# A change to a kernel

A Trainium2 kernel in raw Bass. Each change is traced through the code before it is run; then its result is given, and at the end why.

## The inputs

From the reference program:

~~~python
D_MODEL = 2048
BATCH = 1
SEQ = 256
DEPTH = 2
CHUNK = 64
N_MIXERS = 2
Q_BLOCK = 128
MLA_HEADS = 16
QK_NOPE = 128
QK_ROPE = 64
V_HEAD = 128
Q_LORA = 512
KV_LORA = 512
ROPE_THETA = 10000.0
MLA_QK = QK_NOPE + QK_ROPE
MLA_WIDTH = MLA_HEADS * V_HEAD
MLA_IN = Q_LORA + KV_LORA + QK_ROPE + MLA_WIDTH
ML_HEADS = 8
ML_QK = 128
ML_V = 256
ML_QK_WIDTH = ML_HEADS * ML_QK
ML_WIDTH = ML_HEADS * ML_V
CONV_W = 4
ML_IN = 2 * ML_QK_WIDTH + 2 * ML_WIDTH + 2 * ML_HEADS + ML_WIDTH
ALPHA = (2 * DEPTH) ** 0.25
BETA = (8 * DEPTH) ** -0.25
EPS = 1e-6
DEPTH_2 = 1
HEAD_DIM = 128
N_HEADS_A = D_MODEL // 256
N_KV_A = max(1, N_HEADS_A // 4)
N_HEADS_B = D_MODEL // 256
GRID_W = 64
NA_ROWS = 8
NA_COLS = 16
ROPE_AXIS_DIM = HEAD_DIM // 2
D_FF = -(-(8 * D_MODEL) // (3 * 256)) * 256
NORM_EPS = 1e-6
D_IN = sum(IN_SPLITS)
_drawn_inputs = setup_inputs
def setup_inputs(seed=0):
    out = dict(first_inputs(seed))
    for name, value in second_inputs(seed + 1).items():
        if name != "x":
            out[name + "_2"] = value
    return out
def setup_inputs(seed=0):
    import zlib
    import numpy as np
    out = dict(_drawn_inputs(seed))
    spreads = {}
    factors = {'mla_q_norm': 8.0,
     'mla_kv_norm': 8.0,
     'ml_conv_b': 8.0,
     'ml_head_norm': 8.0,
     'b_ada_2': 3.21,
     'norm1_w_2': 8.0,
     'q_norm_w_2': 8.0,
     'k_norm_w_2': 8.0,
     'nat_rpb_2': 8.0,
     'norm2_w_2': 3.644}
    for name, (base, spread) in spreads.items():
        noise = np.random.default_rng([zlib.crc32(name.encode()), seed]).standard_normal(out[name].shape)
        drawn = base * np.exp(spread * noise) if base else spread * noise
        out[name] = __import__('jax').numpy.asarray(drawn.astype(out[name].dtype))
    for name, factor in factors.items():
        out[name] = (out[name] * factor).astype(out[name].dtype)
    return out
~~~

## The kernel

This version passes the check below. Parts that the changes do not touch are left out, as marked.

~~~python
from contextlib import ExitStack
import concourse.bass as bass
from concourse import mybir
import numpy as np
ALU = mybir.AluOpType
ACT = mybir.ActivationFunctionType
AX_X = mybir.AxisListType.X
F32 = mybir.dt.float32
F32R = mybir.dt.float32r
I32 = mybir.dt.int32
P = 128
SEQ = 256
TOK = SEQ // P
D = 2048
KD = D // P
COLS = 1024
HALF = 512
RING = 4
# ... lines 19 to 26 left out
N_A, N_KV, HD = 8, 2, 128
GRID_W, NA_COLS, REL_R, REL_C = 64, 16, 6, 31
# ... lines 29 to 33 left out
for _name, _n in (("q_norm", 4), ("kv_norm", 4), ("ln_w0", 16), ("ln_b0", 16), ("head_norm", 16), ("conv_w", 64),
                  ("conv_b", 16), ("norm1", 16), ("norm2", 16), ("c", 16)):
# ... lines 36 to 38 left out
for _name, _n in (("ident", 128), ("inv_freq", 32), ("causal", 256), ("window", 64), ("toeplitz", 191),
                  ("cos", 128), ("sin", 128), ("select", 1024)):
# ... lines 41 to 56 left out
B_VB = B_KB + 16
B_MERGE = B_VB + 16
B_WO = B_MERGE + 96
B_FFN = B_WO + 32
B_DOWN = B_FFN + 16 * FFN_PASSES
TURN_PLAN = (
    "c:dve z0:act kr:act krt@0:act z1@1:act cT:split8 krT:act qn0@1:act qn1:act qr:act kn0:dve kn1:act qrT:dve "
    "v0:act v1:act mo0@1:dve mo1:dve "
# ... lines 65 to 71 stand in the diff
LAST_IN_GROUP = {}
FREED = {}
SPLIT_BASE = {}
_total = {"act": 0, "dve": 0, "split": 0, "taps": 0, "product": 0}
_group, _last = 1, {0: None, 1: None}
for _entry in TURN_PLAN:
    _name, _who = _entry.split(":")
    _name, _, _at = _name.partition("@")
# ... lines 80 to 90 left out
for _n, _name in enumerate(("mv0", "mv1", "mo_0", "mo_1", "mz0", "mz1")):
    LAST_BLOCK[_name] = B_VOZ + 16 * (_n + 1)
for _name, _end in (("ga0", 16), ("ga1", 32), ("gb0", 48), ("gb1", 64), ("oa0", 72), ("ob0", 80), ("oa1", 88),
                    ("ob1", 96)):
    LAST_BLOCK[_name] = B_MERGE + _end
for _p in range(FFN_PASSES):
    LAST_BLOCK[f"ffn{_p}"] = B_FFN + 16 * (_p + 1)
BANKS_BEFORE = {_name: 4 * _n for _n, _name in enumerate(
    ("cT", "x1Ta", "x1Tb", "yTa", "yTb", "hTa", "hTb", "mTa", "mTb", "h2Ta", "h2Tb"))}
TURN_COUNT = {}
for _name in GROUP:
    if _name not in LAST_BLOCK and _name not in BANKS_BEFORE:
# ... lines 103 to 114 stand in the diff
    K = 1024
    BASE = 16512
    with ExitStack() as ctx:
        def at(name, kb, shape, dt=F32):
            return nc.alloc_sbuf_tensor_at(name, shape, dt, offset=BASE + int(kb * K))
        def sem(name):
            return ctx.enter_context(nc.semaphore(name))
        raw = at("raw", 0, [P, RING, COLS])
        hi = at("hi", 16, [P, RING, COLS], F32R)
        lo = at("lo", 32, [P, RING, COLS], F32R)
        XH = at("XH", 48, [P, KD, SEQ], F32R)
        XL = at("XL", 64, [P, KD, SEQ], F32R)
        X = at("X", 80, [P, TOK, D])
# ... lines 128 to 162 left out
        qa_tok = at("qa_tok", 128, [P, TOK, N_A, HD])
        yaL = at("yaL", 128, [P, N_A, SEQ], F32R)
        g_row = at("g_row", 136, [P, D])
        qaT = at("qaT", 144, [P, N_A, SEQ])
        yaH = at("yaH", 144, [P, N_A, SEQ], F32R)
        qbT = at("qbT", 152, [P, N_A, SEQ])
        ybH = at("ybH", 152, [P, N_A, SEQ], F32R)
# ... lines 170 to 183 stand in the diff
        xsq = at("xsq", 64, [P, 2 * TOK, COLS])
        g2_row = at("g2_row", 96, [P, D])
        final_row = at("final_row", 56, [P, D])
        tmp = at("tmp", 200, [P, COLS])
        ident = at("ident", 204, [P, P])
# ... lines 189 to 200 left out
        nmax2 = at("nmax2", 206.96875, [P, 32])
        rsum2 = at("rsum2", 207.09375, [P, 32])
        rinv2 = at("rinv2", 207.21875, [P, 32])
# ... lines 204 to 235 left out
        ps = ctx.enter_context(nc.psum_tensor("ps", [P, 8 * HALF], F32))
        w_landed = [sem(f"w_landed{i}") for i in range(RING)]
        hi_ready, lo_ready = sem("hi_ready"), sem("lo_ready")
        block_done = sem("block_done")
        tiles_turned = sem("tiles_turned")
        turn_done = sem("turn_done")
        tile_split = sem("tile_split")
        taps_done = sem("taps_done")
        product_done = sem("product_done")
        freed_sem = {"act": sem("act_freed"), "dve": sem("dve_freed"), "split": tile_split, "taps": taps_done,
                     "product": product_done}
        ada_landed = [sem(f"ada_landed{i}") for i in range(RING)]
        ada_used = sem("ada_used")
        acc_zero = sem("acc_zero")
        bias_landed = [sem(f"bias_landed{i}") for i in range(4)]
        s_dve, s_act = sem("s_dve"), sem("s_act")
        events = {}
        def ev(name):
            if name not in events:
                events[name] = sem("e_" + name)
            return events[name]
# ... lines 257 to 265 stand in the diff
            o = PACK[name][0] + k
            return pk[:, o:o + 1]
        def complete(name):
# ... lines 269 to 273 left out
        def T(name, tok, w=COLS):
            g = grp(name) + tok * 2 * HALF
            return ps[:, g:g + w]
        def landed(n, j):
            two = max(0, min(n + 1, B_DOWN) - B_FFN)
            two = (two + RING - 1 - j) // RING if two > 0 else 0
            return 16 * (n // RING + 1 + two)
# ... lines 281 to 285 left out
        flat = "p a b -> p (a b)"
        block = ctx.enter_context(nc.Block())
        @block.sync
        def _(sp):
            def rows(w, k):
                return w[bass.ds(k * P, P), :] if not isinstance(k, int) else w[k * P:(k + 1) * P, :]
            def stream(n0, nb, source):
# ... lines 293 to 300 left out
                with sp.Fori(first, nb // RING) as g:
                    for j in range(RING):
                        dst, src = source(RING * g + j, j)
                        sp.wait_ge(lo_ready, n0 + RING * g + j - RING + 1)
# ... lines 305 to 369 left out
        def _(pool):
# ... lines 371 to 449 left out
        def _(act):
            own = [0]
            def link(ins):
                own[0] += 1
                ins.then_inc(s_act, 1)
                act.wait_ge(s_act, own[0])
            def hi_block(n, j, count):
                act.wait_ge(w_landed[j], count)
                if not isinstance(n, int) or n >= RING:
                    act.wait_ge(block_done, n - RING + 1)
                nc.scalar.copy(hi[:, j, :], raw[:, j, :]).then_inc(hi_ready, 1)
            def first4(n0):
                for j in range(RING):
                    hi_block(n0 + j, j, landed(n0 + j, j))
# ... lines 464 to 468 left out
            def rest(n0, nb, g0=1):
                c0 = landed(n0, 0)
                with act.Fori(g0, nb // RING) as g:
                    for j in range(RING):
                        hi_block(RING * g + (n0 + j), j, 16 * g + c0)
            def rest_blocks(n0, b0, b1, before=lambda b: None):
                for b in range(b0, b1):
                    before(b)
                    hi_block(n0 + b, b % RING, landed(n0 + b, b % RING))
# ... lines 478 to 482 left out
            def each_tok(name, dst, func=None, scale=1.0, width=COLS, src=lambda ap: ap):
                turn(name)
                for tok in range(TOK):
                    if func is not None:
                        ins = nc.scalar.activation(dst(tok), src(T(name, tok, width)), func)
                    elif scale != 1.0:
                        ins = nc.scalar.mul(dst(tok), src(T(name, tok, width)), scale)
                    else:
                        ins = nc.scalar.copy(dst(tok), src(T(name, tok, width)))
                ins.then_inc(freed_sem["act"], 1)
# ... lines 493 to 511 left out
            def half_squares(q, event, scratch):
                for tok in range(TOK):
                    act.wait_ge(ev(event), 2 * q + tok + 1)
                    nc.scalar.activation(scratch(tok, q), X[:, tok, q * COLS:(q + 1) * COLS], ACT.Square,
                                         accum_out=ss[:, 2 * q + tok:2 * q + tok + 1]).then_inc(ev("x_squares"), 1)
            def rms_tile(n, squares):
                act.wait_ge(ev("x_squares"), squares)
                act.wait_ge(ev("rms"), n)
                nc.scalar.mul(h_norm[:, 1, :], X[:, 1, :], ry[:, 1:2]).then_inc(ev("h_normed"), 1)
            def attention(S, units, pr, prT, nm, rs, keys, H):
                for i in range(units + 6):
# ... lines 523 to 529 stand in the diff
                        nc.scalar.copy(prT[:, u % 2, 0:nk], ps[:, b:b + nk]).then_inc(S["copied"], 1)
                    if i < units:
                        u = i
                        nk = keys(u)
# ... lines 534 to 545 stand in the diff
                if q == 0:
                    first4(B_C)
            act.wait_ge(ev("pack"), 16)
            nc.scalar.activation(c_act[:, :], pk[:, PACK["c"][0]:PACK["c"][0] + 16], ACT.Silu).then_inc(ev("c_act"), 1)
# ... lines 550 to 555 left out
            for i in range(4):
                if i >= 2:
                    act.wait_ge(ev("c_squares"), i - 1)
                nc.scalar.activation(tmp[:, (i % 2) * HALF:(i % 2 + 1) * HALF], ps[:, g + i * HALF:g + (i + 1) * HALF],
                                     ACT.Square, accum_out=ss[:, i:i + 1]).then_inc(ev("c_squares"), 1)
            act.wait_ge(ev("small1"), 16)
            nc.scalar.copy(small_hi[:, :, :], small_raw[:, :, :]).then_inc(ev("small_hi"), 1)
# ... lines 563 to 566 left out
            nc.scalar.copy(krf[:, :], ps[0:ROPE, grp("kr"):grp("kr") + SEQ]).then_inc(freed_sem["act"], 1)
# ... lines 568 to 599 left out
            nc.scalar.activation(X[:, 1, :], X[:, 1, :], ACT.Identity, scale=ry[:, 1:2], bias=shift_col[:, :]) \
              .then_inc(ev("normed"), 1)
            operand_full(("x1Ta", "x1Tb"), "x1_full", lambda k: col("ln_w0", k), lambda k: col("ln_b0", k))
            rest(B_CONV, 16)
            def conv_before(q):
                g = grp(("mlq", "mlk")[q])
                def do(b):
                    for k in range(2 * (b - 4), 2 * (b - 4) + 2) if b < 8 else ():
                        f = 8 * q + k
                        nc.scalar.activation(conv_tmp[:, k, :], ps[:, g + k * SEQ:g + (k + 1) * SEQ], ACT.Identity,
                                             scale=col("conv_w", 3 * 16 + f), bias=col("conv_b", f)) \
                          .then_inc(ev("last_tap"), 1)
                    if 7 <= b < 15:
                        act.wait_ge(taps_done, 8 * q + b - 6)
                        nc.scalar.activation(qkT[:, b - 7, q, :], conv_tmp[:, b - 7, :], ACT.Silu).then_inc(ev("qk"), 1)
# ... lines 615 to 619 left out
            nc.scalar.copy(small_hi[:, :, 0:40], small_raw[:, :, 0:40]).then_inc(ev("small_hi"), 1)
# ... lines 621 to 630 left out
            nc.scalar.activation(ge[:, :], ge[:, :], ACT.Ln, bias=1.0).then_inc(ev("log1p"), 1)
            rest(B_VOZ + 16, 16)
            act.wait_ge(ev("stabiliser"), 1)
            nc.scalar.activation(gF[:, :], gF[:, :], ACT.Exp, scale=-1.0).then_inc(ev("exp_m"), 1)
# ... lines 635 to 642 left out
            def heads_before(b):
                if b >= 6 and (b - 6) % 4 == 0:
                    h = (b - 6) // 4
                    act.wait_ge(M2["arg"], h + 1)
                    nc.scalar.activation(decay[:, h % 2, :], decay[:, h % 2, :], ACT.Exp).then_inc(M2["exp"], 1)
                if b >= 9 and (b - 9) % 4 == 0:
                    h = (b - 9) // 4
                    for tok in range(TOK):
# ... lines 651 to 654 left out
                        nc.scalar.activation(tmp[:, (u % 4) * ML_V:(u % 4 + 1) * ML_V], h_tok[:, h, tok, :], ACT.Square,
                                             accum_out=ss[:, u:u + 1]).then_inc(M2["sq"], 1)
# ... lines 657 to 661 left out
            for name, k0, b0, b1 in (("yTa", 0, 3, 8), ("yTb", 8, 8, 16)):
                for k in range(8):
# ... lines 664 to 666 left out
                    nc.scalar.mul(XH[:, k0 + k, :], ps[:, o:o + SEQ], col("head_norm", k0 + k)).then_inc(M2["hi"], 1)
# ... lines 668 to 672 left out
            nc.scalar.copy(toep_r[:, :], toep[:, :]).then_inc(ev("toep_r"), 1)
            act.wait_ge(ev("rel"), 64)
            nc.scalar.copy(rel_parts[:, :, :], rel[:, :, :]).then_inc(ev("rel_hi"), 1)
# ... lines 676 to 700 left out
            whole("qb", qbT[:, :, :].rearrange(flat), HD_SCALE)
            rest(B_KB, 16)
            first4(B_VB)
            whole("kb", kbT[:, :, :].rearrange(flat))
            rest(B_VB, 16)
            first3(B_MERGE)
            each_tok("vb", lambda t: vb_tok[:, t, :])
# ... lines 708 to 722 stand in the diff
            first4(B_WO)
            for name in ("mTa", "mTb"):
                g = grp(name)
                for k in range(4):
                    k0 = (8 if name == "mTb" else 0) + 2 * k
                    bank_turned(name, k)
                    nc.scalar.copy(XH[:, k0:k0 + 2, :].rearrange(flat), ps[:, g + k * HALF:g + (k + 1) * HALF]) \
# ... lines 730 to 751 left out
            def ffn_out(p, parity):
# ... lines 753 to 759 left out
                nc.scalar.copy(dst, tmp[:, :].rearrange("p (k t) -> p k t", k=4)).then_inc(ev("ffn_hi"), 1)
# ... lines 761 to 783 left out
        def _(dve):
# ... lines 785 to 791 left out
            def link(ins):
                after(mark(ins))
            def lo_block(n, j):
                dve.wait_ge(hi_ready, n + 1)
                nc.vector.tensor_tensor(lo[:, j, :], raw[:, j, :], hi[:, j, :].bitcast(F32), ALU.subtract) \
                  .then_inc(lo_ready, 1)
            def ada_block(u, k):
# ... lines 799 to 805 left out
                nc.vector.scalar_tensor_tensor(out=acc, in0=ada_raw[:, m % RING, :], scalar=c_act[:, k:k + 1], in1=acc,
                                               op0=ALU.mult, op1=ALU.add).then_inc(ada_used, 1)
            def first4(n0):
                for j in range(RING):
                    lo_block(n0 + j, j)
# ... lines 811 to 813 left out
            def rest(n0, nb, name=None, hooks=(), g0=1):
                if name not in ADA_BESIDE and not hooks:
                    with dve.Fori(g0, nb // RING) as g:
                        for j in range(RING):
                            lo_block(RING * g + (n0 + j), j)
                    return
                rest_blocks(n0, RING, nb, nb, name, hooks)
            def rest_blocks(n0, b0, b1, nb, name=None, hooks=(), before=lambda b: None, beside=None):
                name, start = beside or (name, 0)
                nb -= start
                count = ADA_BESIDE.get(name, 0)
                for b in range(b0, b1):
                    before(b)
                    lo_block(n0 + b, b % RING)
                    done = b - start - RING
                    for m in range(count * done // (nb - RING), count * (done + 1) // (nb - RING)):
                        ada_block((ADA_FIRST[name] + m) // KD, (ADA_FIRST[name] + m) % KD)
                    if done < len(hooks):
                        hooks[done]()
# ... lines 833 to 882 left out
            def split_operand(first, event):
                for k in range(0, KD, 2):
                    src = tmp[:, (k % 4) * SEQ:(k % 4 + 2) * SEQ]
                    h, l = (m[:, k:k + 2, :].rearrange(flat) for m in (XH, XL))
                    dve.wait_ge(ev(event), k // 2 + 1)
                    link(nc.vector.tensor_copy(h, src))
                    nc.vector.tensor_tensor(l, src, h.bitcast(F32), ALU.subtract).then_inc(tile_split, 1)
            def attention(S, units, nm, rs, ri, yt, keys, prepare, gate, H, L):
                inverse = {}
                for i in range(units + 6):
# ... lines 893 to 899 stand in the diff
                          .then_inc(S["maxed"], 1)
                    if 1 <= i <= units:
                        u = i - 1
                        dve.wait_ge(S["exped"], u + 1)
                        mark(nc.vector.reciprocal(ri[:, u:u + 1], rs[:, u:u + 1]))
# ... lines 905 to 911 stand in the diff
                            dve.wait_ge(S["backed"], (u - 4) // 2 + 1)
                        if gate is None:
                            ins = nc.vector.tensor_scalar(yt[:, u % 4, :], ps[:, b:b + P], ri[:, u:u + 1], None,
                                                          ALU.mult)
                        else:
                            ins = nc.vector.scalar_tensor_tensor(out=yt[:, u % 4, :], in0=ps[:, b:b + P],
                                                                 scalar=ri[:, u:u + 1], in1=gate(u), op0=ALU.mult,
                                                                 op1=ALU.mult)
                        ins.then_inc(S["scaled"], 1)
# ... lines 921 to 927 stand in the diff
            nc.vector.memset(ones[:, :], 1.0).then_inc(ev("ones"), 1)
            for q in range(4):
                dve.wait_ge(ev("x_hi"), q + 1)
                nc.vector.tensor_tensor(XL[:, 4 * q:4 * q + 4, :], xT_raw[:, 4 * q:4 * q + 4, :],
                                        XH[:, 4 * q:4 * q + 4, :].bitcast(F32), ALU.subtract).then_inc(ev("x_lo"), 1)
# ... lines 933 to 972 left out
            nc.vector.tensor_tensor(small_lo[:, :, :], small_raw[:, :, :], small_hi[:, :, :].bitcast(F32),
                                    ALU.subtract).then_inc(ev("small_lo"), 1)
# ... lines 975 to 1031 left out
            nc.vector.tensor_scalar(X[:, 0, :], X[:, 0, :], mvar[:, 0, 0:1], ry[:, 0:1], ALU.subtract, ALU.mult) \
              .then_inc(ev("normed"), 1)
            lo_block(B_CONV + 3, 3)
            split_operand("x1Ta", "x1_full")
            def x1_rows(i):
                def do():
                    tok = i // 2
                    if i == 0:
                        dve.wait_ge(ev("rows0"), 32)
                        dve.wait_ge(*complete("x1Tb"))
                    if i % 2:
                        dve.wait_ge(ev("x1_rows"), i)
                    nc.vector.tensor_tensor(X[:, tok, :], X[:, tok, :], (row_b if i % 2 else row_w)[:, :],
                                            ALU.add if i % 2 else ALU.mult).then_inc(ev("x1_rows"), 1)
# ... lines 1046 to 1048 left out
            def conv_before(q):
                g = grp(("mlq", "mlk")[q])
                def do(b):
                    if not 5 <= b < 13:
                        return
                    k = b - 5
                    f = 8 * q + k
                    dve.wait_ge(ev("last_tap"), 8 * q + (k | 1) + 1)
                    for s in range(1, TAPS):
                        ins = nc.vector.scalar_tensor_tensor(
                            out=conv_tmp[:, k, s:], in0=ps[:, g + k * SEQ:g + (k + 1) * SEQ - s],
                            scalar=col("conv_w", (TAPS - 1 - s) * 16 + f), in1=conv_tmp[:, k, s:],
                            op0=ALU.mult, op1=ALU.add)
                        ins.then_inc(taps_done, 1) if s == TAPS - 1 else link(ins)
# ... lines 1063 to 1067 left out
            nc.vector.tensor_tensor(small_lo[:, :, 0:40], small_raw[:, :, 0:40], small_hi[:, :, 0:40].bitcast(F32),
                                    ALU.subtract).then_inc(ev("small_lo"), 1)
# ... lines 1070 to 1090 left out
            nc.vector.tensor_tensor(gF[:, :], gF[:, :], gM[:, :], ALU.add).then_inc(ev("stabiliser"), 1)
# ... lines 1092 to 1105 left out
            def decay_argument(h):
# ... lines 1107 to 1121 left out
                nc.vector.scalar_tensor_tensor(out=decay[:, h % 2, SEQ:SEQ + P], in0=ps[:, b + P:b + SEQ],
                                               scalar=G_col[:, 1, h:h + 1], in1=causal[:, 0:P], op0=ALU.add,
                                               op1=ALU.add).then_inc(M2["arg"], 1)
# ... lines 1125 to 1172 left out
            def split_y(name, k0):
                for k in range(8):
                    dve.wait_ge(M2["hi"], k0 + (k | 1) + 1)
# ... lines 1176 to 1200 left out
            nc.vector.tensor_tensor(rel_parts[64:, :, :], rel[64:, :, :], rel_parts[64:, :, :].bitcast(F32),
                                    ALU.subtract).then_inc(ev("rel_parts"), 1)
# ... lines 1203 to 1241 left out
            def rope_heads(x, heads, tok, event):
# ... lines 1243 to 1255 left out
                def sums():
                    mark(nc.vector.tensor_tensor(x0, t[0], t[1], ALU.subtract))
                    nc.vector.tensor_tensor(x1, t[2], t[3], ALU.add).then_inc(ev(event), 1)
# ... lines 1259 to 1261 left out
            def wait_tables():
                dve.wait_ge(ev("tables2"), 64)
                dve.wait_ge(freed_sem["act"], FREED["qa"][1])
            def wait_kva():
                dve.wait_ge(freed_sem["act"], FREED["kva"][1])
# ... lines 1267 to 1277 left out
            def add_window(c0, c1):
                def do():
                    if c0 == 0:
                        dve.wait_ge(ev("window"), 16)
                        dve.wait_ge(freed_sem["act"], FREED["biasb"][1])
                    v = na_bias[:, c0:c1].rearrange("p c h i -> p c (h i)")
                    mark(nc.vector.tensor_tensor(
                        v, v, window[:, c0:c1].unsqueeze(2).broadcast_to([P, c1 - c0, N_A * REL_R]), ALU.add))
                return do
            rest(B_VB, 16, "vb", steps[22:] + [add_window(16 * i, 16 * i + 16) for i in range(4)])
# ... lines 1288 to 1308 stand in the diff
                for tok in range(TOK):
                    if tok == 0:
# ... lines 1311 to 1318 stand in the diff
                first3(n0) if n == 3 else first4(n0)
                turn(name)
                q = n // 2
# ... lines 1322 to 1328 stand in the diff
                free(ins)
                if n == 1:
                    merge_columns(name, q, first_tok)
                if n < 3:
                    rest(n0, 8, ("ob0", "oa1", "ob1")[n])
            for name in ("mTa", "mTb"):
# ... lines 1335 to 1345 left out
            def gated_residual(name, q, row, event):
                turn(name)
                for tok in range(TOK):
# ... lines 1349 to 1355 left out
                    nc.vector.tensor_tensor(xs, xs, tmp[:, :], ALU.add).then_inc(ev(event), 1)
# ... lines 1357 to 1377 left out
            def ffn_out(p, parity):
# ... lines 1379 to 1384 left out
                nc.vector.tensor_tensor(FL[sl], tmp[:, :].rearrange("p (k t) -> p k t", k=4), FH[sl].bitcast(F32),
                                        ALU.subtract).then_inc(ev("ffn_lo"), 1)
# ... lines 1387 to 1418 left out
        def _(pe):
            mm = nc.tensor.matmul
# ... lines 1421 to 1427 left out
            def token_major(name, n0, nb, H, L, need=None, width=COLS, per_block=1, blocks=None,
                            then=lambda b: None):
                b0, b1 = blocks or (0, nb)
                g = start(name) if b0 == 0 else grp(name)
                for b in range(b0, b1):
                    j = b % RING
                    pe.wait_ge(lo_ready, n0 + b + 1)
                    for sub in range(per_block):
                        k = b * per_block + sub
                        if need is not None:
                            pe.wait_ge(*need(k))
                        for tok in range(TOK):
                            xh, xl = (m[:, k, tok * P:(tok + 1) * P] for m in (H, L))
                            for x, w, first in ((xh, hi, k == 0), (xh, lo, False), (xl, hi, False)):
                                for c in range(COLS // per_block // HALF):
                                    o = g + (2 * tok + c) * HALF
                                    c0 = (sub + c) * HALF
                                    ins = mm(ps[:, o:o + HALF], x, w[:, j, c0:c0 + HALF], start=first,
                                             stop=(k == nb * per_block - 1 and x is xl), skip_group_check=True)
                    ins.then_inc(block_done, 1)
                    then(b)
# ... lines 1449 to 1455 left out
            def feature_major(name, n0, nb, H, L, need=None, per=1):
                g = start(name)
                for j in range(RING):
                    pe.wait_ge(lo_ready, n0 + j + 1)
# ... lines 1460 to 1463 left out
                if nb > RING:
                    with pe.Fori(1, nb // RING) as gg:
                        for j in range(RING):
                            pe.wait_ge(lo_ready, RING * gg + (n0 + j + 1))
# ... lines 1468 to 1480 left out
            def transposes(name, tiles, waits={}):
                g = start(name)
                for n, (o, src) in enumerate(tiles):
                    if n in waits:
                        pe.wait_ge(*waits[n])
                    ins = nc.tensor.transpose(ps[0:src.shape[1], g + o:g + o + P], src, ident[:, :])
                    if name in BANKS_BEFORE and n % 4 == 3:
                        ins.then_inc(tiles_turned, 1)
                if name not in BANKS_BEFORE:
                    done(ins)
            def operand_tiles(src, k0):
                return [(k * SEQ + tok * P, src[:, tok, (k0 + k) * P:(k0 + k + 1) * P])
                        for k in range(8) for tok in range(TOK)]
            def attention(S, units, pr, prT, yt, keys, operands, values):
                for i in range(units + 6):
# ... lines 1496 to 1502 stand in the diff
                        for n, (q, kk) in enumerate(ops):
                            ins = mm(ps[:, b:b + nk], q, kk, start=(n == 0), stop=(n == len(ops) - 1),
                                     skip_group_check=True)
# ... lines 1506 to 1512 stand in the diff
                        for t in range(keys(u) // P):
                            ins = nc.tensor.transpose(ps[:, b + t * P:b + (t + 1) * P], pr[:, u % 3, t * P:(t + 1) * P],
                                                      ident[:, :])
# ... lines 1516 to 1522 stand in the diff
                        n = keys(u) // P
                        for t in range(n):
                            ins = mm(ps[:, b:b + P], prT[:, u % 2, t * P:(t + 1) * P], values(u, t), start=(t == 0),
                                     stop=(t == n - 1), skip_group_check=True)
                        ins.then_inc(S["summed"], 1)
                    if i >= 6 and i % 2 == 0:
                        h = (i - 6) // 2
                        pe.wait_ge(S["scaled"], 2 * h + 2)
# ... lines 1531 to 1537 stand in the diff
            token_major("c", B_C, 16, XH, XL, lambda k: (ev("x_lo"), k // 4 + 1))
            token_major("z0", B_Z, 16, XH, XL)
            small_linear("kr", ROPE, 1)
            g = start("krt")
            pe.wait_ge(ev("ident"), 16)
# ... lines 1543 to 1563 left out
            def mla_operands(u):
                h, blk = u // 2, u % 2
                r0 = (h % 2) * ROPE
                t, nk = slice(blk * P, (blk + 1) * P), P * (1 + blk)
# ... lines 1568 to 1572 left out
            pe.wait_ge(ev("normed"), 2)
# ... lines 1574 to 1581 left out
            def ada_columns(name, units):
                g = start(name)
                pe.wait_ge(ada_used, 16 * units)
                for vec in range(2):
                    for k in range(KD):
                        o = g + 16 * vec + k
                        ins = mm(ps[:, o:o + 1], acc_s[:, vec, k * P:(k + 1) * P], ones[:, 0:1], start=True, stop=True,
                                 skip_group_check=True)
# ... lines 1590 to 1600 left out
            def head_scores(h):
# ... lines 1602 to 1604 left out
                mm(ps[:, b:b + SEQ], select[:, h, :], ge[:, :], start=True, stop=True,
                   skip_group_check=True).then_inc(M2["bc"], 1)
# ... lines 1607 to 1611 left out
                mm(ps[:, b + SEQ:b + SEQ + P], kk[:, P:SEQ], qq[:, P:SEQ], start=True, stop=True,
                   skip_group_check=True).then_inc(M2["st"], 1)
# ... lines 1614 to 1654 left out
            for name, kc0, kc1 in (("biasa", 0, 40), ("biasb", 40, GRID_W)):
                g = start(name)
                for kc in range(kc0, kc1):
                    o = g + (kc - kc0) // 10 * HALF + (kc - kc0) % 10 * N_A * REL_R
                    c0 = GRID_W - 1 - kc
# ... lines 1660 to 1666 left out
            token_major("qa", B_QA, 16, XH, XL, lambda k: (tile_split, SPLIT_BASE["hTa"] + k // 2 + 1))
            token_major("kva", B_KVA, 8, XH, XL, per_block=2)
            feature_major("qb", B_QB, 16, XH, XL)
            feature_major("kb", B_KB, 16, XH, XL)
            token_major("vb", B_VB, 16, XH, XL)
            pe.wait_ge(ev("qk_roped"), 4)
            ada_row("g1", 12)
# ... lines 1674 to 1700 stand in the diff
            ada_columns("ada2", 20)
            pe.wait_ge(ev("h_normed"), 4)
            transposes("h2Ta", operand_tiles(h_norm, 0))
            transposes("h2Tb", operand_tiles(h_norm, 8))
            def ffn_pass(p, parity, freed=None, tiles=None):
                g = ((GROUP["ffn0"] + parity) % 2) * 4 * HALF
                if freed is None:
# ... lines 1708 to 1750 left out
    tok = np.arange(SEQ)
# ... lines 1752 to 1792 left out
~~~

## The check

Each version is built for the chip and then run in the instruction-level simulator with its race detector on. The run must end, and the outputs must be finite and agree with the reference within bounds. A version can fail by a data race, a semaphore race, a deadlock, NaN or inf, wrong values, a read of memory that it has not written, or a refusal by the build. The simulator fills memory that was never written with NaN and refuses most reads of bytes that still belong to an earlier tile.

## Change 1, to the kernel above

~~~diff
--- before.py
+++ after.py
@@ -65,7 +65,7 @@
     "x1Ta@1:split4 x1Tb:split4 mlq:taps8 mlk:taps8 mv0:act gates:dve mv1:act mo_0:act mo_1:act mz0:act mz1@0:act "
     "yTa:split8 lo0:dve yTb:split8 lo1@1:dve "
     "biasa:act biasb:act ada1:dve hTa@1:split4 hTb:split4 qa:act kva:act qb:act kb:act vb:act g1:act qaT:act kaT:act "
-    "ga0@0:act ga1:act gb0:act gb1:act oa0:dve ob0:dve oa1:dve ob1:dve mTa:split4 wo0:dve mTb:split4 wo1@0:dve "
+    "ga0@0:act ga1@0:act gb0@0:act gb1:act oa0:dve ob0:dve oa1:dve ob1:dve mTa:split4 wo0:dve mTb:split4 wo1@0:dve "
     "g2:act ada2:dve h2Ta:split4 h2Tb:split4").split() \
     + [f"ffn{i}:product1" for i in range(FFN_PASSES)] + ["down0:dve", "down1:dve"]
 GROUP = {}
@@ -103,12 +103,19 @@
         TURN_COUNT[_name] = len(TURN_COUNT) + 1
 ADA_BESIDE = {"z0": 16, "z1": 16, "mo0": 16, "mo1": 16, "mlq": 14, "mlk": 14, "mv0": 16, "mv1": 16, "mo_0": 20,
               "mo_1": 20, "mz0": 6, "mz1": 6, "lo0": 16,
-              "qa": 16, "kb": 8, "vb": 16, "ga0": 22, "ga1": 22, "gb0": 22, "gb1": 22, "oa0": 6, "ob0": 6, "oa1": 6,
-              "ob1": 6, "wo0": 20, "wo1": 20}
+              "qa": 18, "kva": 4, "kb": 8, "vb": 16, "ga0": 12, "ga1": 22, "gb0": 22, "gb1": 22, "oa0": 6, "ob0": 6,
+              "oa1": 6, "ob1": 6, "wo0": 22, "wo1": 22}
 ADA_FIRST = {}
 for _name, _n in ADA_BESIDE.items():
     ADA_FIRST[_name] = sum(ADA_BESIDE[_m] for _m in ADA_FIRST)
 N_UNITS = sum(ADA_BESIDE.values()) // KD
+STEPS_AFTER = {}
+_step = 0
+for _block in range(31):
+    _n = 2 if _block in (3, 6, 9, 12, 15) else 1
+    STEPS_AFTER[_block] = tuple(range(_step, _step + _n))
+    _step += _n
+assert _step == 36
 def two_block_kernel(nc, positions, x, xT, pack, const, gate_b, qk_norm, rpbT, mla_w_in, mla_w_qb, mla_w_kvb,
                      mla_w_out, ml_w_in, ml_w_out, ln_w, ln_b, w_ada, b_ada, w_in, w_oa, w_ob, w_out, w_gate, w_up,
                      w_down, final_w, out):
@@ -170,14 +177,13 @@
         kbT = at("kbT", 160, [P, N_A, SEQ])
         ybL = at("ybL", 160, [P, N_A, SEQ], F32R)
         vb_tok = at("vb_tok", 168, [P, TOK, N_A * HD])
-        sig_a = at("sig_a", 168, [P, TOK, D])
-        sig_b = at("sig_b", 184, [P, TOK, D])
+        sig_a = at("sig_a", 168, [P, 2, TOK, COLS])
+        sig_b = at("sig_b", 184, [P, 2, TOK, COLS])
         kva_tok = at("kva_tok", 176, [P, TOK, 4, HD])
         kaT = at("kaT", 180, [P, N_KV, SEQ])
         na_bias = at("na_bias", 182, [P, GRID_W, N_A, REL_R])
         prob2 = at("prob2", 194, [P, 3, SEQ])
         probT2 = at("probT2", 197, [P, 2, SEQ])
-        y_tok2 = at("y_tok2", 199, [P, 4, P])
         merged = sig_a
         FH = at("FH", 112, [P, KF, SEQ], F32R)
         FL = at("FL", 156, [P, KF, SEQ], F32R)
@@ -257,9 +263,16 @@
         def att_sems(tag):
             return {n: sem(f"{tag}_{n}") for n in ("scored", "maxed", "exped", "turned", "copied", "summed", "scaled",
                                                    "backed", "hi", "lo")}
-        A1, A3 = att_sems("mla"), att_sems("blk")
-        def bank(S, n):
-            return ((n + 4) % 8 if S is A1 else n) * HALF
+        A1 = att_sems("mla")
+        A3 = {n: sem(f"blk_{n}") for n in ("scored", "maxed", "exped", "normed", "turned", "copied", "summed", "hi",
+                                           "lo")}
+        def bank(n):
+            return (n + 4) % 8 * HALF
+        def score_slot(u):
+            return (4 + u % 2) * HALF
+        turn_slot, value_slot = 6 * HALF, 7 * HALF
+        def blk_head(h):
+            return (ybH, ybL, h) if h < N_A else (yaH, yaL, h - N_A)
         M2 = {n: sem(f"ml_{n}") for n in ("prep", "prepc", "st", "bc", "arg", "exp", "w", "pv", "h", "sq", "y",
                                           "hi")}
         def col(name, k):
@@ -523,7 +536,7 @@
                     if 2 <= i < units + 2:
                         u = i - 2
                         nk = keys(u)
-                        b = bank(S, 3 + u % 2)
+                        b = bank(3 + u % 2)
                         act.wait_ge(S["turned"], u + 1)
                         if u >= 2:
                             act.wait_ge(S["summed"], u - 1)
@@ -534,12 +547,12 @@
                         act.wait_ge(S["maxed"], u + 1)
                         if u >= 3:
                             act.wait_ge(S["turned"], u - 2)
-                        nc.scalar.activation(pr[:, u % 3, 0:nk], ps[:, bank(S, u % 3):bank(S, u % 3) + nk], ACT.Exp,
+                        nc.scalar.activation(pr[:, u % 3, 0:nk], ps[:, bank(u % 3):bank(u % 3) + nk], ACT.Exp,
                                              bias=nm[:, u:u + 1], accum_out=rs[:, u:u + 1]).then_inc(S["exped"], 1)
                     if i >= 6 and i % 2 == 0:
                         h = (i - 6) // 2
                         act.wait_ge(S["backed"], h + 1)
-                        nc.scalar.copy(H(h), ps[:, bank(S, 7):bank(S, 7) + SEQ]).then_inc(S["hi"], 1)
+                        nc.scalar.copy(H(h), ps[:, bank(7):bank(7) + SEQ]).then_inc(S["hi"], 1)
             for q in range(4):
                 act.wait_ge(ev(f"xT{q}"), 16)
                 nc.scalar.copy(XH[:, 4 * q:4 * q + 4, :], xT_raw[:, 4 * q:4 * q + 4, :]).then_inc(ev("x_hi"), 1)
@@ -708,15 +721,43 @@
             whole("g1", g_row[:, :])
             whole("qaT", qaT[:, :, :].rearrange(flat), HD_SCALE)
             whole("kaT", kaT[:, :, :].rearrange(flat), width=2 * SEQ)
-            attention(A3, 32, prob2, probT2, nmax2, rsum2, lambda u: SEQ,
-                      lambda h: yaH[:, h, :] if h < N_A else ybH[:, h - N_A, :])
+            def blk_step(i):
+                if i < 32:
+                    act.wait_ge(A3["maxed"], i + 1)
+                    if i >= 3:
+                        act.wait_ge(A3["turned"], i - 2)
+                    o = score_slot(i)
+                    nc.scalar.activation(prob2[:, i % 3, :], ps[:, o:o + SEQ], ACT.Exp, bias=nmax2[:, i:i + 1],
+                                         accum_out=rsum2[:, i:i + 1]).then_inc(A3["exped"], 1)
+                if i >= 3 and i % 2 and i < 34:
+                    h = (i - 3) // 2
+                    act.wait_ge(A3["turned"], 2 * h + 2)
+                    if h:
+                        act.wait_ge(A3["summed"], h)
+                    nc.scalar.copy(probT2[:, :, :].rearrange(flat), ps[:, turn_slot:turn_slot + HALF]) \
+                      .then_inc(A3["copied"], 1)
+                if i >= 4 and i % 2 == 0:
+                    h = (i - 4) // 2
+                    H, _, hh = blk_head(h)
+                    act.wait_ge(A3["summed"], h + 1)
+                    nc.scalar.copy(H[:, hh, :], ps[:, value_slot:value_slot + SEQ]).then_inc(A3["hi"], 1)
+            def gate(name, sig, q):
+                each_tok(name, lambda t: sig[:, q, t, :], ACT.Sigmoid)
             fourth(B_MERGE)
-            rest(B_MERGE, 16)
-            for n, (name, sig) in enumerate((("ga0", sig_a), ("ga1", sig_a), ("gb0", sig_b), ("gb1", sig_b))):
-                first4(B_MERGE + 16 * (n + 1))
-                c0 = n % 2 * COLS
-                each_tok(name, lambda t: sig[:, t, c0:c0 + COLS], ACT.Sigmoid)
-                rest(B_MERGE + 16 * (n + 1), 16 if n < 3 else 8)
+            for b in range(4, 48):
+                if b == 19:
+                    act.wait_ge(A3["summed"], N_A)
+                    gate("ga0", sig_a, 0)
+                if b == 35:
+                    act.wait_ge(A3["summed"], 2 * N_A)
+                    gate("ga1", sig_a, 1)
+                for i in STEPS_AFTER.get(b - 4, ()):
+                    blk_step(i)
+                hi_block(B_MERGE + b, b % RING, landed(B_MERGE + b, b % RING))
+            for n, (name, q) in enumerate((("gb0", 0), ("gb1", 1))):
+                first4(B_MERGE + 16 * (n + 3))
+                gate(name, sig_b, q)
+                rest(B_MERGE + 16 * (n + 3), 16 if n < 1 else 8)
             for n in range(3):
                 first4(B_MERGE + 72 + 8 * n)
                 rest(B_MERGE + 72 + 8 * n, 8)
@@ -893,7 +934,7 @@
                     if i < units:
                         u = i
                         nk = keys(u)
-                        b = bank(S, u % 3)
+                        b = bank(u % 3)
                         dve.wait_ge(S["scored"], u + 1)
                         prepare(u, b, nk)
                         nc.vector.tensor_reduce(nm[:, u:u + 1], ps[:, b:b + nk], AX_X, ALU.max, negate=True) \
@@ -905,7 +946,7 @@
                         inverse[u] = own[0]
                     if 4 <= i < units + 4:
                         u = i - 4
-                        b = bank(S, 5 + u % 2)
+                        b = bank(5 + u % 2)
                         after(inverse[u])
                         dve.wait_ge(S["summed"], u + 1)
                         if u >= 4:
@@ -921,7 +962,7 @@
                     if i >= 7 and i % 2 == 1:
                         h = (i - 7) // 2
                         dve.wait_ge(S["hi"], h + 1)
-                        nc.vector.tensor_tensor(L(h), ps[:, bank(S, 7):bank(S, 7) + SEQ], H(h).bitcast(F32),
+                        nc.vector.tensor_tensor(L(h), ps[:, bank(7):bank(7) + SEQ], H(h).bitcast(F32),
                                                 ALU.subtract) \
                           .then_inc(S["lo"], 1)
             skip = lambda: None
@@ -1288,21 +1329,45 @@
             first3(B_MERGE)
             after(own[0])
             dve.wait_ge(ev("qk_roped"), 4)
-            def add_bias(u, b, nk):
-                if u >= 16:
-                    h, blk = (u - 16) // 2, u % 2
+            def add_bias(u, b):
+                if u < 16:
+                    h, blk = u // 2, u % 2
                     i0 = 2 - 2 * blk
                     v = ps[:, b:b + SEQ].rearrange("p (r c) -> p r c", r=4)
                     link(nc.vector.tensor_tensor(v, v, na_bias[:, :, h, i0:i0 + 4].rearrange("p c r -> p r c"),
                                                  ALU.add))
-            attention(A3, 32, nmax2, rsum2, rinv2, y_tok2, lambda u: SEQ, add_bias, None,
-                      lambda h: yaH[:, h, :] if h < N_A else ybH[:, h - N_A, :],
-                      lambda h: yaL[:, h, :] if h < N_A else ybL[:, h - N_A, :])
+            def blk_step(i):
+                if i < 32:
+                    o = score_slot(i)
+                    dve.wait_ge(A3["scored"], i + 1)
+                    add_bias(i, o)
+                    nc.vector.tensor_reduce(nmax2[:, i:i + 1], ps[:, o:o + SEQ], AX_X, ALU.max, negate=True) \
+                      .then_inc(A3["maxed"], 1)
+                if 1 <= i <= 32:
+                    u = i - 1
+                    dve.wait_ge(A3["exped"], u + 1)
+                    link(nc.vector.reciprocal(rinv2[:, u:u + 1], rsum2[:, u:u + 1]))
+                    nc.vector.tensor_scalar(prob2[:, u % 3, :], prob2[:, u % 3, :], rinv2[:, u:u + 1], None,
+                                            ALU.mult).then_inc(A3["normed"], 1)
+                if i >= 5 and i % 2:
+                    h = (i - 5) // 2
+                    H, L, hh = blk_head(h)
+                    dve.wait_ge(A3["hi"], h + 1)
+                    nc.vector.tensor_tensor(L[:, hh, :], ps[:, value_slot:value_slot + SEQ],
+                                            H[:, hh, :].bitcast(F32), ALU.subtract).then_inc(A3["lo"], 1)
+            def blk_before(off):
+                def do(b):
+                    for i in STEPS_AFTER.get(off + b - 4, ()):
+                        blk_step(i)
+                return do
             lo_block(B_MERGE + 3, 3)
-            rest(B_MERGE, 16, "ga0")
+            rest_blocks(B_MERGE, 4, 16, 16, "ga0", before=blk_before(0))
             for n, name in enumerate(("ga1", "gb0", "gb1")):
-                first4(B_MERGE + 16 * (n + 1))
-                rest(B_MERGE + 16 * (n + 1), 16, name)
+                n0, before = B_MERGE + 16 * (n + 1), blk_before(16 * (n + 1))
+                for b in range(RING):
+                    before(b)
+                    lo_block(n0 + b, b)
+                rest_blocks(n0, 4, 16, 16, name, before=before)
             first4(B_MERGE + 64)
             rest(B_MERGE + 64, 8, "oa0")
             def merge_columns(name, q, first_tok):
@@ -1311,8 +1376,8 @@
                         after(first_tok)
                     else:
                         dve.wait_ge(freed_sem["dve"], FREED[name][1])
-                    m = merged[:, tok, q * COLS:(q + 1) * COLS]
-                    nc.vector.tensor_tensor(m, m, sig_b[:, tok, q * COLS:(q + 1) * COLS], ALU.add) \
+                    m = merged[:, q, tok, :]
+                    nc.vector.tensor_tensor(m, m, sig_b[:, q, tok, :], ALU.add) \
                       .then_inc(ev("merged"), 1)
             for n, name in enumerate(("oa0", "ob0", "oa1", "ob1")):
                 n0 = B_MERGE + 72 + 8 * n
@@ -1322,7 +1387,7 @@
                 sig = (sig_a, sig_b)[n % 2]
                 dve.wait_ge(freed_sem["act"], FREED[("ga", "gb")[n % 2] + str(q)][1])
                 for tok in range(TOK):
-                    v = sig[:, tok, q * COLS:(q + 1) * COLS]
+                    v = sig[:, q, tok, :]
                     ins = nc.vector.tensor_tensor(v, v, T(name, tok), ALU.mult)
                     if tok == 0:
                         first_tok = mark(ins)
@@ -1496,7 +1561,7 @@
                     if i < units:
                         u = i
                         nk = keys(u)
-                        b = bank(S, u % 3)
+                        b = bank(u % 3)
                         if u >= 3:
                             pe.wait_ge(S["exped"], u - 2)
                         ops = operands(u)
@@ -1506,7 +1571,7 @@
                         ins.then_inc(S["scored"], 1)
                     if 2 <= i < units + 2:
                         u = i - 2
-                        b = bank(S, 3 + u % 2)
+                        b = bank(3 + u % 2)
                         pe.wait_ge(S["exped"], u + 1)
                         if u >= 2:
                             pe.wait_ge(S["copied"], u - 1)
@@ -1516,7 +1581,7 @@
                         ins.then_inc(S["turned"], 1)
                     if 3 <= i < units + 3:
                         u = i - 3
-                        b = bank(S, 5 + u % 2)
+                        b = bank(5 + u % 2)
                         pe.wait_ge(S["copied"], u + 1)
                         if u >= 2:
                             pe.wait_ge(S["scaled"], u - 1)
@@ -1531,7 +1596,7 @@
                         if h >= 1:
                             pe.wait_ge(S["lo"], h)
                         for tok in range(TOK):
-                            ins = nc.tensor.transpose(ps[:, bank(S, 7) + tok * P:bank(S, 7) + (tok + 1) * P],
+                            ins = nc.tensor.transpose(ps[:, bank(7) + tok * P:bank(7) + (tok + 1) * P],
                                                       yt[:, (2 * h + tok) % 4, :], ident[:, :])
                         ins.then_inc(S["backed"], 1)
             pe.wait_ge(ev("ones"), 1)
@@ -1674,27 +1739,52 @@
             transposes("qaT", [(h * SEQ + tok * P, qa_tok[:, tok, h, :]) for h in range(N_A) for tok in range(TOK)])
             transposes("kaT", [(h * SEQ + tok * P, kva_tok[:, tok, h, :]) for h in range(N_KV) for tok in range(TOK)])
             pe.wait_ge(freed_sem["act"], FREED["kaT"][1])
-            def blk_operands(u):
-                h, blk = (u % 16) // 2, u % 2
-                t = slice(blk * P, (blk + 1) * P)
-                if u < 16:
-                    return [(qaT[:, h, t], kaT[:, h // (N_A // N_KV), :])]
-                return [(qbT[:, h, t], kbT[:, h, :])]
-            def blk_values(u, t):
-                h = (u % 16) // 2
-                return kva_tok[:, t, N_KV + h // (N_A // N_KV), :] if u < 16 else vb_tok[:, t, h * HD:(h + 1) * HD]
-            attention(A3, 32, prob2, probT2, y_tok2, lambda u: SEQ, blk_operands, blk_values)
+            def blk_step(i):
+                if i < 32:
+                    h, t = (i % 16) // 2, slice(i % 2 * P, (i % 2 + 1) * P)
+                    q, k = (qbT[:, h, t], kbT[:, h, :]) if i < 16 else (qaT[:, h, t], kaT[:, h // (N_A // N_KV), :])
+                    if i >= 2:
+                        pe.wait_ge(A3["exped"], i - 1)
+                    o = score_slot(i)
+                    mm(ps[:, o:o + SEQ], q, k, start=True, stop=True, skip_group_check=True).then_inc(A3["scored"], 1)
+                if i >= 4 and i % 2 == 0:
+                    h = (i - 4) // 2
+                    pe.wait_ge(A3["copied"], h + 1)
+                    if h >= 1:
+                        pe.wait_ge(A3["lo"], h)
+                    o = value_slot
+                    for t in range(TOK):
+                        v = vb_tok[:, t, h * HD:(h + 1) * HD] if h < N_A \
+                            else kva_tok[:, t, N_KV + (h - N_A) // (N_A // N_KV), :]
+                        ins = mm(ps[:, o:o + SEQ], v, probT2[:, t, :], start=(t == 0), stop=(t == TOK - 1),
+                                 skip_group_check=True)
+                    ins.then_inc(A3["summed"], 1)
+                if 2 <= i < 34:
+                    u = i - 2
+                    pe.wait_ge(A3["normed"], u + 1)
+                    if u >= 2 and u % 2 == 0:
+                        pe.wait_ge(A3["copied"], u // 2)
+                    for t in range(TOK):
+                        o = turn_slot + t * SEQ + u % 2 * P
+                        ins = nc.tensor.transpose(ps[:, o:o + P], prob2[:, u % 3, t * P:(t + 1) * P], ident[:, :])
+                    ins.then_inc(A3["turned"], 1)
+            def blk_after(off):
+                def do(b):
+                    for i in STEPS_AFTER.get(off + b, ()):
+                        blk_step(i)
+                return do
+            for n, name in enumerate(("ga0", "ga1", "gb0")):
+                token_major(name, B_MERGE + 16 * n, 16, XH, XL, then=blk_after(16 * n))
             pe.wait_ge(A3["lo"], 16)
-            for n, name in enumerate(("ga0", "ga1", "gb0", "gb1")):
-                token_major(name, B_MERGE + 16 * n, 16, XH, XL)
+            token_major("gb1", B_MERGE + 48, 16, XH, XL)
             for n, name in enumerate(("oa0", "ob0", "oa1", "ob1")):
                 token_major(name, B_MERGE + 64 + 8 * n, 8, *((yaH, yaL) if n % 2 == 0 else (ybH, ybL)))
             pe.wait_ge(ev("merged"), 2)
-            transposes("mTa", operand_tiles(merged, 0))
+            transposes("mTa", operand_tiles(merged[:, 0], 0))
             m_tiles = lambda k: (tile_split, SPLIT_BASE["mTa"] + k // 2 + 1)
             token_major("wo0", B_WO, 16, XH, XL, m_tiles, blocks=(0, 5))
             pe.wait_ge(ev("merged"), 4)
-            transposes("mTb", operand_tiles(merged, 8))
+            transposes("mTb", operand_tiles(merged[:, 1], 0))
             token_major("wo0", B_WO, 16, XH, XL, m_tiles, blocks=(5, 16))
             token_major("wo1", B_WO + 16, 16, XH, XL)
             ada_row("g2", 24)
~~~

### Trace

1. Hunks, in the diff's order.
 - `TURN_PLAN`: `ga1` and `gb0` are pinned to group 0 (banks 0-3).
 - `ADA_BESIDE`: new counts and a new `kva` entry. `STEPS_AFTER` places 36 steps after blocks 0-30.
 - SBUF: `sig_a` and `sig_b` become `[P, 2, TOK, COLS]`; `y_tok2` goes.
 - Semaphores: A3 gains `normed` and loses `scaled` and `backed`. `bank` loses its S argument; score, turn and value slots appear in banks 4-7.
 - ACT: `blk_step`, with the gates moved to b==19 and b==35. DVE: `add_bias` now for u<16, plus normalisation of `prob2` in place.
 - Merge: indices become `[:, q, tok, :]`.
 - PE: steps run inside `token_major`'s `then`, values are produced already transposed, and `merged[:, q]` feeds the transposes.

2. Step table. Blocks 3, 6, 9, 12 and 15 take two steps: block 3 has (3,4), 14 has (18), 15 has (19,20), 16 has (21), 30 has (35). The total is 36, as asserted. ACT runs block k's steps before hi block k+4, and DVE before lo block k+4 (`off + b - 4`). DVE offsets 0, 16 and 32 continue without a gap: `ga1` begins at key 12.

3. Can PE, ACT and DVE wait in a circle?
 - PE step i needs `exped` i-1 (ACT step i-2), `copied` h+1 with h=(i-4)/2 (ACT step i-1), `lo` h (DVE step i-1) and `normed` i-1 (DVE step i-1).
 - DVE step i needs `scored` i+1 (PE step i), `exped` i (ACT step i-1) and `hi` h+1 (ACT step i-1).
 - ACT step i needs `maxed` i+1 (DVE step i), `turned` i-1 (PE step i), `summed` h (PE step i-1) on an odd step and `summed` h+1 (PE step i) on an even one.
 - PE depends only on earlier steps, DVE on PE's same step, ACT on both. There is no cycle.
 - Step 4: PE wants `copied`>=1 from ACT step 3, which wants `turned`>=2 from PE step 3. Step 18: `copied`>=8 comes from ACT step 17. Step 34: `copied`>=16 comes from ACT step 33, inside `i < 34`. DVE step 35 gives `lo` 16.

4. Does weight streaming close a circle? Hi block b waits for `block_done` through block b-4. PE's step after block b-4 needs ACT and DVE steps only, and those stand before hi and lo block b. At b=7, PE has finished block 3 with lo block 3 already available, so steps 3 and 4 proceed.

5. Can the early gates hang? At b==19 ACT has run step 18, and `summed`>=8 comes from PE step 18 after block 14. Completion of `ga0` is counted in blocks: `LAST_BLOCK["ga0"]` is B_MERGE+16 and it has no `TURN_COUNT`. `ins.then_inc(block_done, 1)` precedes `then(b)`, so PE stalling in step 20 on `copied` 9 cannot withhold block 15. ACT frees `ga0`, then runs step 19. At b==35 ACT has run all 36 steps; `summed` 16 comes from PE step 34, after block 29. Block 31 needs only hi 31, already made. Closed.

6. PSUM slots. Scores alternate banks 4 and 5, and PE's rewrite waits for unit i-2's `exped`, which follows DVE's `maxed`. Transposes use bank 6: unit 2h+2 waits for `copied` h+1. Values use bank 7: head h waits for `lo` h, and `lo` waits for `hi`. Per the Trainium skill's PSUM page, engines must be kept apart per bank and quadrant, and a start flag clears bits of the output's bank only; the gate groups accumulate in banks 0-3, untouched. The attention's banks last held `qaT`, freed on the ACT count before `kaT`, which PE awaits. `gb1` takes group 1 only after `lo`>=16, which also follows the last `exped`, `copied` and `hi`.

7. Which bytes do the gates overwrite? `sig_a[:, 0]` is 168-176 KiB, over `vb_tok`; its last read is head 7's value product, covered by `summed`>=8. `sig_a[:, 1]` is 176-184, over `kva_tok`, `kaT` and the first 2 KiB of `na_bias`; `summed`>=16 follows every score, value and bias read, the bias reads through `maxed`, `exped`, `normed` and `turned`. `sig_b` is 184-200, over the rest of `na_bias`, `prob2` and `probT2`, and is written after that same wait.

8. Head outputs. `ybH[:, hh]` lies on `qbT[:, hh]` and `ybL[:, hh]` on `kbT[:, hh]`; head hh's scores precede its sum. `yaH` lies on `qaT` the same way, with `kaT` elsewhere. `yaL` lies on `qa_tok`, whose transposes ended before `kaT` was freed.

9. Is the mathematics the same? `turn_slot + t*SEQ + u%2*P` holds keys on partitions and 256 queries per key tile. The product of `v` [keys, 128] with `probT2[:, t, :]` gives [128, 256] in head-feature layout. Normalising each query row of `prob2` first replaces the later scaling. Bias moves to units 0-15 together with `qbT`/`kbT`; a-heads use `kva_tok` index 2+(h-8)//4. Operands stay F32.

10. Ring of `prob2`: ACT's unit i waits for `turned` i-2, so unit i-3 has been read. The Vector page of the Trainium skill says its pipeline drain does not protect a same-engine read after write; `link(reciprocal)` and the `link` in `add_bias` supply that wait.

11. Ada counts: +2 qa, +4 kva, -10 ga0, +4 wo gives zero. The cumulative count after vb is 238, after gb1 316, after wo1 384, which is 24 units. `g1` needs 192, reached at `lo0` as before; `ada2` needs 320, passed in `oa0`. Unit 16 begins at 256, inside `ga1` as before. Whether DVE's `kva` call passes the name "kva" is in left-out lines, so it stays open.

12. Merge: `merged[:, 0]` is [P, TOK, COLS], and `operand_tiles(..., 0)` reaches columns 0-1023; `merged[:, 1]` does the same for the second half. `merge_columns` uses the same q. FREED order ga0, ga1, gb0, gb1 matches ACT's order. ACT's tail covers blocks 48-63, then 64-71.

13. Forecast: no printed line yields a fault. The riskiest access is the `ga1` gate over `kva_tok`, `kaT` and `na_bias`, closed by `act.wait_ge(A3["summed"], 2 * N_A)`. What remains is the unseen `kva` call, where a missing name would starve `ada_used`.

Verdict before the run: it passes the check (chance of passing: 80 in 100).

### Result

The version passed the check. It also gave the right result on a Trainium2 chip.

## Why change 1 passed

A near version failed with a data race:

~~~text
PsumBankConflict: PSUM bank conflict (core 0): DVE READ(ps) and the earlier PE WRITE(ps) both use PSUM bank 4, partitions 0-31, and nothing orders them: the earlier instruction is PE instruction #5658 and engine DVE is only synchronized with PE instructions through #5645.
Prior Instruction I-15500 :  PE Matmult out=[dt.float32@ps_set+2304:[[4096, 128], [1, 256]]] in=[dt.float32@kbT_97_set:[[2048, 128], [1, 256]], dt.float32@qbT_95_set+128:[[2048, 128], [1, 128]]] start_tensor_calc=True stop_tensor_calc=True tile_size=(128, 128) tile_position=(0, 0)  update:S[blk_scored]++1
[cut]
~~~

From that version to this one (the hunks that bear on the fault; 3 others are left out):

~~~diff
--- before.py
+++ after.py
@@ -270,8 +270,6 @@
             return (n + 4) % 8 * HALF
         def score_slot(u):
-            return 4 * HALF + (u % 4) * SEQ
-        turn_slot = 6 * HALF
-        def value_slot(h):
-            return 7 * HALF + (h % 2) * SEQ
+            return (4 + u % 2) * HALF
+        turn_slot, value_slot = 6 * HALF, 7 * HALF
         def blk_head(h):
             return (ybH, ybL, h) if h < N_A else (yaH, yaL, h - N_A)
@@ -1746,6 +1744,6 @@
                     h, t = (i % 16) // 2, slice(i % 2 * P, (i % 2 + 1) * P)
                     q, k = (qbT[:, h, t], kbT[:, h, :]) if i < 16 else (qaT[:, h, t], kaT[:, h // (N_A // N_KV), :])
-                    if i >= 4:
-                        pe.wait_ge(A3["exped"], i - 3)
+                    if i >= 2:
+                        pe.wait_ge(A3["exped"], i - 1)
                     o = score_slot(i)
                     mm(ps[:, o:o + SEQ], q, k, start=True, stop=True, skip_group_check=True).then_inc(A3["scored"], 1)
~~~

The place most easily broken is the score bank. PE writes a unit's scores while DVE may still be adding bias to, or reducing, the previous unit. The passing code puts consecutive units in different banks: `return (4 + u % 2) * HALF`. Before a bank is reused, PE runs `pe.wait_ge(A3["exped"], i - 1)`. ACT's exp of unit i-2 itself waited for `maxed` i-1, so both DVE and ACT have finished with that bank.

The near version packed two units per bank with `4 * HALF + (u % 4) * SEQ`, and waited only from `i >= 4`. The message's output offset 2304 is 4*512+256, which is slot 1 in bank 4, and `qbT_95_set+128` makes it unit 1. Nothing held that write behind DVE's read of bank 4. That read was likely unit 0's, in the other half; the message does not print its instruction.

Disjoint columns do not help. The message gives the rule that a shared bank and partitions must be ordered, and the Trainium skill's PSUM page agrees, by bank and quadrant. The near version also put two value slots in bank 7; its run stopped earlier, so a failure there is not run.

The trace in hindsight. Step 6 decided it: score banks 4 and 5 alternate, and reuse waits on `exped`, which follows `maxed`. Step 13 named the `ga1` gate as riskiest; the near run shows the score banks were a nearer danger.

Step 3 is false in one place: "ACT step `i` needs `maxed` i+1, `turned` i-1 (PE step i)". That holds on odd steps only; on even steps from 4 to 30 the wait is `turned` i-2, from PE step i-1. The conclusion of no cycle stands. Step 5 also says that block 31 needs only hi 31. `token_major` waits on `lo_ready`, so it also needs DVE's lo block 31. DVE's steps before that block need nothing from ACT beyond the 36 steps already run, so the gate still closes.

The recounts of 36 steps and of 238, 316 and 384 ada blocks agree. Step 11 left open whether DVE's hidden `kva` call passes its name; the pass makes a starved `ada_used` there unlikely. The completion and group rules behind steps 5 and 6 also rest partly on left-out lines.

To carry over. When scores are spread over PSUM slots so that PE can run ahead of DVE and ACT, check by bank rather than by column that each write is either in another bank or behind a wait that covers every reader of that bank.
